# A change to a kernel

A Trainium2 kernel in raw Bass. Each change is traced through the code before it is run; then its result is given, and at the end why.

## The inputs

From the reference program:

~~~python
D_MODEL = 1024
BATCH = 1
SEQ = 512
DEPTH = 2
DEC_BATCH = 8
DEC_SEQ = 8
PAST_LEN = 2048
PAGE_SIZE = 128
HEAD_DIM = 64
N_MIXERS = 4
H_A = D_MODEL // (N_MIXERS * HEAD_DIM)
H_B = D_MODEL // (N_MIXERS * HEAD_DIM)
H_C = D_MODEL // (N_MIXERS * HEAD_DIM)
H_D = D_MODEL // (N_MIXERS * HEAD_DIM)
MIX_WIDTH = (H_A + H_B + H_C + H_D) * HEAD_DIM
DK_B = HEAD_DIM // 2
GLA_RANK = 16
GLA_TAU = 16.0
CHUNK = 64
Q_BLOCK = 128
ROPE_THETA = 500000.0
ROPE_DIMS = HEAD_DIM // 4
DILATIONS = ((128, 1), (512, 4), (2048, 16))
MAX_WINDOW = 2048
SB_BIAS_INIT = -6.0
D_FF = 2 * D_MODEL
EPS = 1e-6
PROJ_SIZES = (
    H_A * HEAD_DIM, H_A * HEAD_DIM, H_A * HEAD_DIM, H_A, H_A, H_A * HEAD_DIM,
    H_B * DK_B, H_B * DK_B, H_B * HEAD_DIM, H_B * HEAD_DIM, GLA_RANK,
    H_C * HEAD_DIM, H_C * HEAD_DIM, H_C * HEAD_DIM,
    H_D * HEAD_DIM, H_D * HEAD_DIM, H_D * HEAD_DIM,
)
N_IN = sum(PROJ_SIZES)
kernel_name = "hybrid_mlstm_gla_dilated_stickbreak_decoder_step"
~~~

The reference program's inputs, by name, type and shape:

~~~text
x_prompt: float32 [1, 512, 1024]
x_sample: float32 [8, 8, 1024]
cache_sb_k: float32 [2, 160, 128, 4, 64]
cache_sb_v: float32 [2, 160, 128, 4, 64]
page_table: int32 [8, 16]
cache_win_k: float32 [2, 8, 2048, 4, 64]
cache_win_v: float32 [2, 8, 2048, 4, 64]
state_mlstm_c: float32 [2, 8, 4, 64, 64]
state_mlstm_n: float32 [2, 8, 4, 64]
state_mlstm_m: float32 [2, 8, 4]
state_gla_s: float32 [2, 8, 4, 32, 64]
g_ffn1_pre: float32 [2, 1024]
w_ffn1_in: float32 [2, 1024, 4096]
w_ffn1_out: float32 [2, 2048, 1024]
g_ffn1_post: float32 [2, 1024]
g_mix_pre: float32 [2, 1024]
w_in: float32 [2, 1024, 3352]
b_ig: float32 [2, 4]
b_fg: float32 [2, 4]
g_head_a: float32 [2, 256]
w_gla_a2: float32 [2, 16, 128]
b_gla_a: float32 [2, 128]
g_head_b: float32 [2, 256]
b_sb: float32 [2, 4]
w_out: float32 [2, 1024, 1024]
g_mix_post: float32 [2, 1024]
g_ffn2_pre: float32 [2, 1024]
w_ffn2_in: float32 [2, 1024, 4096]
w_ffn2_out: float32 [2, 2048, 1024]
g_ffn2_post: float32 [2, 1024]
~~~

## The kernel

This version passes the check below. Parts that the changes do not touch are left out, as marked.

~~~python
from contextlib import ExitStack, contextmanager
import numpy as np
import concourse.bass as bass
from concourse import mybir
ALU = mybir.AluOpType
ACT = mybir.ActivationFunctionType
AX = mybir.AxisListType
F32 = mybir.dt.float32
I32 = mybir.dt.int32
F32R = mybir.dt.float32r
D_MODEL = 1024
SEQ = 512
DEPTH = 2
DEC_BATCH = 8
DEC_SEQ = 8
PAST_LEN = 2048
PAGE = 128
N_PAGES = PAST_LEN // PAGE
N_POOL = DEC_BATCH * N_PAGES * 5 // 4
HD = 64
H = 4
DK_B = HD // 2
RANK = 16
TAU = 16.0
CHUNK = 64
D_FF = 2 * D_MODEL
EPS = 1e-6
ROPE_HALF = HD // 8
THETA = 500000.0
DILATIONS = ((128, 1), (512, 4), (2048, 16))
NEG = -1e30
P = 128
KC = D_MODEL // P
W4 = H * HD
NS = DEC_BATCH * DEC_SEQ
NT = SEQ + NS
PT_TILES = SEQ // P
TILES = PT_TILES + 1
ROWS = [P] * PT_TILES + [NS]
HALF = NT // 2
FF = D_FF // P
SIZES = (W4, W4, W4, H, H, W4, H * DK_B, H * DK_B, W4, W4, RANK, W4, W4, W4, W4, W4, W4)
NAMES = ("aq", "ak", "av", "ai", "af", "ao", "bq", "bk", "bv", "bg", "blr", "cq", "ck", "cv", "dq", "dk", "dv")
COL = {n: sum(SIZES[:i]) for i, n in enumerate(NAMES)}
N_IN = sum(SIZES)
# ... lines 46 to 51 stand in the diff
    return slice(t * P, t * P + ROWS[t])
PARTS = ((slice(0, P), slice(0, PT_TILES)), (slice(0, NS), slice(PT_TILES, TILES)))
def constants():
    f = np.float32
    c = {}
    c["ident"] = np.eye(P, dtype=f)
    p = np.arange(P)
    u = np.arange(SEQ)
    def log_count(delta):
        n = sum(((delta >= 0) & (delta <= w) & (delta % d == 0)).astype(np.int64) for w, d in DILATIONS)
        return np.where(n > 0, np.log(np.maximum(n, 1)), NEG).astype(f)
    c["win_mask"] = log_count(p[:, None] + (SEQ - P) - u[None, :])
    c["strict_mask"] = np.where(p[:, None] > p[None, :], 0, NEG).astype(f)
    c["turned_mask"] = np.where(p[None, :] >= p[:, None], 0, NEG).astype(f)
    c["gla_mask"] = ((p[None, :] >= p[:, None]) & (p[None, :] // CHUNK == p[:, None] // CHUNK)).astype(f)
    s = np.arange(NS)
    same = s[:, None] // DEC_SEQ == s[None, :] // DEC_SEQ
    ok = same & (s[None, :] >= s[:, None])
    c["s_turned_mask"] = np.where(ok, 0, NEG).astype(f)
    c["s_gla_mask"] = ok.astype(f)
# ... lines 72 to 81 stand in the diff
    mine = (g[:, None, None] * SG + rs[None, :, None]) == (s // DEC_SEQ)[None, None, :]
    delta = (rq[:, None] - (s % DEC_SEQ)[None, :])[None]
    c["s_win_new"] = np.where(mine, log_count(delta), NEG).astype(f).transpose(1, 0, 2).copy()
    c["s_sb_new"] = np.where(mine & (delta > 0), 0, NEG).astype(f).transpose(1, 0, 2).copy()
    c["head_cols"] = np.repeat((rh[:, None] == np.arange(H)[None, :]), HD, axis=1).astype(f)
    c["gather_rows"] = ((rs * DEC_SEQ + rq)[:, None] == np.arange(SG * DEC_SEQ)[None, :]).astype(f)
    c["pair_head"] = np.stack([(np.arange(H)[None, :] == 2 * pr + (p // HD)[:, None]) for pr in range(2)],
                              1).astype(f)
    c["bias_rows"] = (np.arange(H)[:, None] == rh[None, :]).astype(f)
    c["head_rows"] = np.repeat(np.eye(H, dtype=f)[:, :, None], P, axis=2)
    first = (np.arange(NT) >= SEQ) & ((np.arange(NT) - SEQ) % DEC_SEQ == 0)
    c["keep_a"] = np.repeat(np.where(first, 0, 1)[None], H, 0).astype(f)
    c["cut_a"] = np.repeat(np.where(first, NEG, 0)[None], H, 0).astype(f)
    start = first | ((np.arange(NT) < SEQ) & (np.arange(NT) % CHUNK == 0))
    c["keep_b"] = np.repeat(np.where(start, 0, 1)[None], P, 0).astype(f)
    q = np.arange(DEC_BATCH // 2)
    req = 2 * q[None, :] + (p // HD)[:, None]
    c["pair_tokens"] = (req[:, :, None] == (s // DEC_SEQ)[None, None, :]).astype(f)
    c["pair_last"] = ((req.T[None] * DEC_SEQ + DEC_SEQ - 1) == s[:, None, None]).astype(f)
    c["token_request"] = ((s // DEC_SEQ)[:, None] == np.arange(DEC_BATCH)[None, :]).astype(f)
    c["request_tokens"] = np.repeat(c["token_request"].T[None], P, 0).copy()
    c["gla_head"] = ((p // DK_B)[:, None] == np.arange(H)[None, :]).astype(f)
    c["gla_cols"] = np.repeat(c["gla_head"], HD, axis=1)
    inv = np.float32(THETA) ** (-np.arange(ROPE_HALF, dtype=f) / np.float32(ROPE_HALF))
    pos = np.concatenate([np.arange(SEQ), PAST_LEN + np.arange(NS) % DEC_SEQ, np.zeros(P - NS)]).astype(f)
    ang = (pos[:, None] * inv[None, :].astype(f)).astype(f)
    for name, fn in (("cos", np.cos), ("sin", np.sin)):
        c[name] = fn(ang).astype(f).reshape(TILES, P, ROPE_HALF).transpose(1, 0, 2).copy()
    return c
RESIDENT = ("ident",)
@contextmanager
def stage(nc, name, sems):
    with ExitStack() as st:
        S = dict(**{s: st.enter_context(nc.semaphore(f"{name}_{s}")) for s in sems.split()})
        st2 = ExitStack()
        def sb(n, shape, dt=F32):
            return st.enter_context(nc.sbuf_tensor(f"{name}_{n}", shape, dt))
        with st2:
            block = st2.enter_context(nc.Block())
# ... lines 121 to 128 left out
def stepper(eng, sem):
    n = [0]
    def step(ins):
        n[0] += 1
        ins.then_inc(sem, 1)
        eng.wait_ge(sem, n[0])
# ... lines 135 to 161 left out
PRE_SEMS = "pre_gain_loaded squares_done rms_done inv_done normed turned h_hi h_lo "
# ... lines 163 to 171 left out
def pre_scalar(act, E, S, B):
    for t, r in enumerate(ROWS):
# ... lines 174 to 184 left out
def pre_vector(dve, E, S, B):
    dve.wait_ge(S["rms_done"], 1)
    dve.reciprocal(B["inv"][:, :], B["rms"][:, :]).then_inc(S["inv_done"], 1)
    dve.wait_ge(S["inv_done"], 1)
# ... lines 189 to 201 left out
def pre_tensor(pe, E, S, B):
    for t, r in enumerate(ROWS):
# ... lines 204 to 216 left out
def post_sync(sp, S, W, w, l, nk, base):
    wv = w[bass.ds(l, 1)].rearrange("o (k p) n -> p (o k) n", p=P)
    for q, (h, k) in enumerate(post_chunks(nk)):
# ... lines 220 to 226 left out
def post_tensor(pe, E, S, W, a_hi, a_lo, nk, base):
    for q, (h, k) in enumerate(post_chunks(nk)):
# ... lines 229 to 231 left out
        for kk in range(4):
            for t, r in enumerate(ROWS):
# ... lines 234 to 254 left out
def post_wait(eng, S, h, t, nk, base):
    if t < TILES - 1:
        eng.wait_ge(S["half_done"], (TILES - 1) * h + t + 1)
    else:
        eng.wait_ge(S["chunk_done"], base + (h + 1) * nk // 4)
def post_scalar(act, E, S, W, y, scratch, rms, nk, base, weight):
# ... lines 261 to 268 left out
    for t, r in enumerate(ROWS):
# ... lines 270 to 276 left out
def post_vector(dve, E, S, W, y, gain, rms, inv, nk, base):
# ... lines 278 to 286 left out
    for t, r in enumerate(ROWS):
# ... lines 288 to 290 left out
    for t, r in enumerate(ROWS):
# ... lines 292 to 390 left out
BLOCKS = (
# ... lines 392 to 404 left out
def project(nc, E, M, l, g_pre, w_in, O):
# ... lines 406 to 408 left out
    with stage(nc, "pr", sems) as (S, sb, block):
# ... lines 410 to 412 left out
        units = []
        for b, (kind, parts) in enumerate(BLOCKS):
            if kind == "turned":
                width = sum(n for _, _, n in parts)
                units += [(b, kind, m, half) for m in range(width // P) for half in range(2)]
                if b == 1:
                    units += [(b, "gates", 0, half) for half in range(2)]
            else:
                units += [(b, kind, t, 0) for t in range(TILES)]
        first_tile = {0: AQ, 1: BQ, 2: DQ}
        numbers = [[n for n, u in enumerate(units) if u[0] == b] for b in range(len(BLOCKS))]
        chunks = 2 * len(BLOCKS)
        @block.sync
        def _(sp):
            sp.dma_start(B["gain"][:], layer_row(g_pre, l)).then_inc(S["pre_gain_loaded"], 16)
            for b, (kind, parts) in enumerate(BLOCKS):
                for hc in range(2):
# ... lines 430 to 434 left out
                    if b == 1:
                        (at, src, width), = parts
                        sp.dma_start(dst[:, :, at:at + width], w_v[:, cs, src:src + width]).then_inc(raw_sem(S, hc), 16)
# ... lines 438 to 441 left out
                    else:
                        if len(parts) == 1:
                            (at, src, width), = parts
                            parts = ((at, src, width // 2), (at + width // 2, src + width // 2, width // 2))
                        for at, src, width in parts:
                            sp.dma_start(dst[:, :, at:at + width], w_v[:, cs, src:src + width]).then_inc(
                                raw_sem(S, hc), 16)
            sp.wait_ge(S["act_out"], (len(units) + 1) // 2)
            sp.wait_ge(S["dve_out"], len(units) // 2)
            n = 0
            for src, pn, sn in ((M["DKV"][:, :, 0:W4], "p_sb_k", "s_sb_k"), (M["DKV"][:, :, W4:], "p_sb_v", "s_sb_v"),
# ... lines 453 to 455 left out
                sp.dma_start(po, src[:, 0:PT_TILES, :]).then_inc(S["stored"], 16)
                sp.dma_start(so, src[:NS, PT_TILES, :]).then_inc(S["stored"], 16)
                n += 2
            sp.wait_ge(S["stored"], 16 * n)
        def raw_count(n):
            return 16 * sum(4 if b == 1 else 2 for b in range(n // 2 + 1))
        @block.tensor
        def _(pe):
            pre_tensor(pe, E, S, B)
            for n in range(chunks):
# ... lines 466 to 468 left out
                for u in numbers[b]:
                    _, kind, m, half = units[u]
# ... lines 471 to 473 left out
                    for c in range(KH):
                        cc = KH * hc + c
                        if kind == "rows":
                            out = E["ps"][:ROWS[m], u % 8, 0:512]
                            ops = (B["hi"][:, cc, tok(m)], B["lo"][:, cc, tok(m)], hi[:, c, :], lo[:, c, :])
                        else:
                            cols = slice(m * P, (m + 1) * P)
                            if kind == "gates":
# ... lines 482 to 488 left out
        def unit_wait(eng, u):
            b = units[u][0]
            if u == numbers[b][-1]:
                eng.wait_ge(S["chunk_done"], 2 * b + 2)
            else:
                eng.wait_ge(S["unit_done"], u + 1 - b)
        def copies(n):
            b, kind, m, half = units[n]
            hs = slice(half * HALF, (half + 1) * HALF)
            bank = E["ps"][:, n % 8, :]
            if kind == "turned":
# ... lines 500 to 502 left out
            if kind == "gates":
# ... lines 504 to 514 left out
        def _(act):
# ... lines 516 to 519 left out
            for n in range(2, chunks + 2):
                if n < chunks:
# ... lines 522 to 524 left out
                if n % 2 == 1:
                    for u in numbers[(n - 2) // 2]:
                        if u % 2 == 0:
                            unit_wait(act, u)
                            for out, src, scale in copies(u):
                                ins = act.activation(out, src, ACT.Copy, scale=scale)
                            ins.then_inc(S["act_out"], 1)
        @block.vector
        def _(dve):
# ... lines 534 to 537 left out
            for n in range(2, chunks + 2):
                if n < chunks:
                    split_vector(dve, S, W, n % 2, n)
                if n % 2 == 1:
                    for u in numbers[(n - 2) // 2]:
                        if u % 2 == 1:
                            unit_wait(dve, u)
                            for out, src, scale in copies(u):
                                if scale == 1.0:
                                    ins = dve.tensor_copy(out, src)
                                else:
                                    ins = dve.tensor_scalar(out, src, scale, None, ALU.mult)
# ... lines 550 to 575 left out
def head_tensor(pe, E, S, h, bank):
    pe.wait_ge(S["head_gated"], len(PARTS))
    for t, r in enumerate(ROWS):
# ... lines 579 to 584 left out
def head_scalar_out(act, E, M, S, chunk, bank):
    for t, r in enumerate(ROWS):
# ... lines 587 to 592 left out
def mlstm(nc, E, M, l, I, O, C):
# ... lines 594 to 598 left out
    with stage(nc, "ml", sems) as (S, sb, block):
# ... lines 600 to 613 left out
        c0 = sb("c0", [P, 4, H, HD + 1])
# ... lines 615 to 642 left out
        np_ = sb("np", [H, HD])
# ... lines 644 to 649 left out
        def _(sp):
# ... lines 651 to 663 left out
            for j in range(2):
                for h in range(H):
                    sp.dma_start(c0[j * HD:(j + 1) * HD, :, h, 0:HD], cv[j, h]).then_inc(S["state"], 16)
# ... lines 667 to 677 left out
            for j in range(2):
                for h in range(H):
                    sp.dma_start(cw[j, h], c0[j * HD:(j + 1) * HD, :, h, 0:HD]).then_inc(S["stored"], 16)
# ... lines 681 to 688 left out
        units = [(h, c) for h in range(H) for c in range(TILES)]
# ... lines 690 to 694 left out
        def _(dve):
# ... lines 696 to 726 left out
            step(dve.tensor_copy(c0[:, :, :, HD], ps[:, 7, 16:32].rearrange("p (q h) -> p q h", q=4)))
# ... lines 728 to 743 left out
            for u, (h, c) in enumerate(units):
# ... lines 745 to 753 left out
            for h in range(H):
                dve.wait_ge(S["out_copied"], H)
                dve.tensor_tensor(c0[:, :, h, :], c0[:, :, h, :],
# ... lines 757 to 759 left out
                dve.tensor_tensor(c0[:, :, h, :], c0[:, :, h, :],
                                  ps[:, h % 2, 0:4 * (HD + 1)].rearrange("p (q e) -> p q e", q=4), ALU.add).then_inc(S["s_state_added"], 1)
            for rs, ts in PARTS:
# ... lines 763 to 767 left out
                for h in range(H):
                    nt = ts.stop - ts.start
                    step(dve.tensor_tensor(hA[rs, ts, h * HD:(h + 1) * HD], oc[rs, h, ts, 0:HD],
                                           den2[rs, ts, h].unsqueeze(2).to_broadcast([rs.stop, nt, HD]), ALU.mult))
            dve.wait_ge(S["gains"], 16)
            dve.wait_ge(S["gate_done"], 2)
            for rs, ts in PARTS:
                nt = ts.stop - ts.start
                step(dve.tensor_tensor(M["AO"][rs, ts, :], M["AO"][rs, ts, :],
                                       gain[rs].unsqueeze(1).to_broadcast([rs.stop, nt, W4]), ALU.mult))
            head_vector(dve, S, HB, hA, M["AO"])
        @block.scalar
        def _(act):
# ... lines 781 to 791 left out
            for u, (h, c) in enumerate(units):
# ... lines 793 to 813 left out
        def _(pe):
            pe.wait_ge(S["exps_done"], 3)
            n = TILES * H
            for k, row in enumerate((wrow, ws, em)):
                for t, r in enumerate(ROWS):
# ... lines 819 to 829 left out
            def scores(u):
                h, c = units[u]
# ... lines 832 to 842 left out
            def outputs(u):
                h, c = units[u]
# ... lines 845 to 854 left out
                else:
# ... lines 856 to 858 left out
                    for q in range(4):
                        mm = pe.matmul(out, qm[:, h, q, :], c0[:, q, h, :], start=False, stop=(q == 3),
# ... lines 861 to 863 left out
            for u in range(len(units) + 1):
                if u < len(units):
# ... lines 866 to 875 left out
            pe.wait_ge(S["weights_done"], len(units))
# ... lines 877 to 888 left out
            pe.transpose(ps[:4 * H, 4, P:2 * P], c0[:, :, :, HD].rearrange("p q h -> p (q h)"), E["ident"][:]).then_inc(S["n_turned"], 1)
            head_tensor(pe, E, S, hA, 2)
def gla(nc, E, M, l, I, O, C):
# ... lines 892 to 896 left out
    with stage(nc, "gl", sems) as (S, sb, block):
# ... lines 898 to 930 left out
        def chunks(x):
# ... lines 932 to 956 left out
        def _(dve):
# ... lines 958 to 972 left out
            for v, mv, rv, size in ((chunks(bsum)[0], chunks(mid)[0], chunks(rest)[0], CHUNK),
                                    (chunks(bsum)[1], chunks(mid)[1], chunks(rest)[1], DEC_SEQ)):
# ... lines 975 to 979 left out
            for n, (dst, x, e) in enumerate(((qi, BQ, y), (qq, BQ, e1), (kk, BK, mid), (kd, BK, rest))):
# ... lines 981 to 992 left out
            for t, r in enumerate(ROWS):
# ... lines 994 to 1024 left out
            for rs, ts in PARTS:
                nt = ts.stop - ts.start
                step(dve.tensor_tensor(M["BVG"][rs, ts, W4:], M["BVG"][rs, ts, W4:],
                                       gain[rs].unsqueeze(1).to_broadcast([rs.stop, nt, W4]), ALU.mult))
# ... lines 1029 to 1031 left out
        def _(act):
# ... lines 1033 to 1047 left out
            for t, r in enumerate(ROWS):
# ... lines 1049 to 1053 left out
        def _(pe):
# ... lines 1055 to 1071 left out
            for t, r in enumerate(ROWS):
# ... lines 1073 to 1112 left out
def rotary(nc, E, M, l, O, C):
    with stage(nc, "ro", "consts dve_step turned_q turned_k act_out dve_out stored rotated") as (S, sb, block):
# ... lines 1115 to 1128 left out
        def _(dve):
            step = stepper(dve, S["dve_step"])
            dve.wait_ge(S["consts"], 32)
            for rs, ts in PARTS:
                for t in range(ts.start, ts.stop):
# ... lines 1134 to 1136 left out
                    for k, (x, f) in enumerate(((x1, cos), (x2, sin), (x1, sin), (x2, cos))):
# ... lines 1138 to 1171 left out
def prompt_attention(nc, E, M, l, kind, qT, kT, v, chunk, I, C):
    sems = ("consts scores_done z_ready maxima negated sums_done inverse act_step dve_step scanned a_ready "
            "turned pt_act pt_dve out_done out_copied")
    window = kind == "window"
    with stage(nc, "pw" if window else "pd", sems) as (S, sb, block):
        ps = E["ps"]
        mask = sb("mask", [P, SEQ if window else P])
# ... lines 1179 to 1185 left out
        n_in = 1 if window else 2
        @block.sync
        def _(sp):
            sp.dma_start(mask[:], C["win_mask" if window else "strict_mask"]).then_inc(S["consts"], 16)
            if not window:
# ... lines 1191 to 1224 left out
        def _(dve):
# ... lines 1226 to 1228 left out
            for i in range(PT_TILES):
# ... lines 1230 to 1233 left out
                if window:
# ... lines 1235 to 1238 left out
                    dve.tensor_scalar(mx[:], mx[:], -1.0, None, ALU.mult).then_inc(S["negated"], 1)
# ... lines 1240 to 1248 left out
                                      ALU.add).then_inc(S["maxima"], 1)
                    dve.wait_ge(S["maxima"], i + 1)
                    dve.wait_ge(S["act_step"], 3 * (i + 1))
                    step(dve.scalar_tensor_tensor(f[:, :, 0:w], z[:, :, 0:w], 0.0, f[:, :, 0:w], ALU.max, ALU.add))
                    for h in range(H):
                        step(dve.tensor_tensor_scan(f[:, h, 0:w][:, ::-1], ones[:, 0:w], f[:, h, 0:w][:, ::-1], 0.0,
                                                    ALU.mult, ALU.add))
                    dve.tensor_tensor(z[:, :, 0:w], z[:, :, 0:w], f[:, :, 0:w], ALU.subtract).then_inc(S["scanned"], 1)
                for h in range(1, H, 2):
                    n = H * i + h
                    dve.wait_ge(S["turned"], n + 1)
                    if n >= 2:
                        dve.wait_ge(S["out_done"], n - 1)
                    dve.tensor_copy(pT[:, 1, 0:w], ps[:, 5, 0:w]).then_inc(S["pt_dve"], 1)
        @block.scalar
        def _(act):
            for i in range(PT_TILES):
                w = (i + 1) * P
                if window:
                    act.wait_ge(S["negated"], i + 1)
                    for h in range(H):
                        act.activation(z[:, h, 0:w], z[:, h, 0:w], ACT.Exp, bias=mx[:, h:h + 1],
                                       accum_out=total[:, h:h + 1]).then_inc(S["sums_done"], 1)
                else:
                    act.wait_ge(S["maxima"], i + 1)
                    act.activation(f[:, :, 0:w], z[:, :, 0:w], ACT.Abs).then_inc(S["act_step"], 1)
                    act.wait_ge(S["act_step"], 3 * i + 1)
                    act.activation(f[:, :, 0:w], f[:, :, 0:w], ACT.Exp, scale=-1.0).then_inc(S["act_step"], 1)
                    act.wait_ge(S["act_step"], 3 * i + 2)
                    act.activation(f[:, :, 0:w], f[:, :, 0:w], ACT.Ln, bias=1.0).then_inc(S["act_step"], 1)
                    act.wait_ge(S["scanned"], i + 1)
                    act.activation(z[:, :, 0:w], z[:, :, 0:w], ACT.Exp).then_inc(S["a_ready"], 1)
                for h in range(0, H, 2):
                    n = H * i + h
                    act.wait_ge(S["turned"], n + 1)
                    if n >= 2:
                        act.wait_ge(S["out_done"], n - 1)
                    act.activation(pT[:, 0, 0:w], ps[:, 4, 0:w], ACT.Copy).then_inc(S["pt_act"], 1)
                for pair in range(2):
# ... lines 1288 to 1294 stand in the diff
    DQT, DKT = M["TR"][:, DQ:DQ + 2, :], M["TR"][:, DK:DK + 2, :]
# ... lines 1296 to 1306 stand in the diff
            chunk0 += len(cks) + 1
    NP_ = len(passes)
    units = [(p, k, j, q["chunks"][k][1]) for p, q in enumerate(passes) for k, j in q["units"]]
    ORDER = []
    for p in range(NP_ + 2):
        if p < NP_:
            ORDER.append(("keys", p))
        if p == 0:
            continue
        if p >= 2:
            ORDER.append(("gather", p - 2))
        if p - 1 < NP_:
            ORDER.append(("values", p - 1))
    def pt_before(p, odd):
        return sum((q["NC"] + 1 + (0 if odd else 1)) // 2 for q in passes[:p])
    sems = ("consts bias_loaded k0 k1 k2 k3 v0 v1 v2 v3 spread q_ready bias_turned bias_ready turned kt_act kt_dve "
            "scores_done z_ready maxed negated abs_done exp_done ln_done f_done sum_done scanned a_ready inv_done "
            "pt_turned pt_act pt_dve out_units out_done rows_ready gathered out_copied ones_ready")
    with stage(nc, "sa", sems) as (S, sb, block):
        ksem, vsem = (S["k0"], S["k1"], S["k2"], S["k3"]), (S["v0"], S["v1"], S["v2"], S["v3"])
        kn = sb("kn", [P, SLOTS, UT, W4])
        vn = sb("vn", [P, SLOTS, UT, W4])
        kt = sb("kt", [P, 2, 2, UT * P])
        z = sb("z", [P, 2, MAXK + NS])
        f = sb("f", [P, MAXK + NS])
        one = sb("one", [P, 1])
        win_mask = sb("win_mask", [P, WIN_TILES * P])
        pT = sb("pT", [P, 2, UT * P])
        new_mask = sb("new_mask", [P, 2, GROUPS, NS])
        head_cols = sb("head_cols", [P, W4])
        gather = sb("gather", [P, SG * DEC_SEQ])
        pair_head = sb("pair_head", [P, 2, H])
        bias_rows = sb("bias_rows", [H, P])
        b = sb("b", [H, 1])
        bcol = sb("bcol", [P, 1])
        qb = sb("qb", [P, NP_, 2, SG, H, DEC_SEQ])
        mx = sb("mx", [P, NP_])
        total = sb("total", [P, NP_])
        rows = sb("rows", [P, W4])
        def load_unit(eng, values, n):
            p, k, j, nt = units[n]
            q = passes[p]
            buf, sem = (vn, vsem[n % SLOTS]) if values else (kn, ksem[n % SLOTS])
            c0, _ = q["chunks"][k]
# ... lines 1351 to 1363 stand in the diff
                _, pages = nc.values_load_multi_w_load_instructions(
                    E["pages"][0:1, at:at + nt], engines=(eng.engine,), min_val=0, max_val=N_POOL - 1,
                    skip_runtime_bounds_check_because="the page table numbers pages of the pool")
# ... lines 1367 to 1374 stand in the diff
                             (gather[:], "gather_rows"), (pair_head[:], "pair_head"), (bias_rows[:], "bias_rows"),
                             (win_mask[:], "s_win_mask")):
                sp.dma_start(dst, C[src]).then_inc(S["consts"], 16)
            sp.dma_start(b[:], layer_col(I["b_sb"], l)).then_inc(S["bias_loaded"], 16)
            nc.disable_value_cache = True
            for n in range(SLOTS):
                load_unit(sp, False, n)
            for n in range(SLOTS):
                load_unit(sp, True, n)
            for what, p in ORDER:
                if what == "gather":
                    continue
                q = passes[p]
                for n in range(q["unit0"], q["unit0"] + len(q["units"])):
                    if n + SLOTS < len(units):
                        sp.wait_ge(S["turned"] if what == "keys" else S["out_units"], n + 1)
                        load_unit(sp, what == "values", n + SLOTS)
            nc.disable_value_cache = False
        @block.tensor
        def _(pe):
            pe.wait_ge(S["consts"], 16 * 7)
            pe.wait_ge(S["bias_loaded"], 16)
            pe.matmul(ps[:, 7, 0:1], bias_rows[:], b[:], start=True, stop=True).then_inc(S["bias_turned"], 1)
            def turn(n):
                arrived(pe, ksem, n)
                if n >= 2:
                    pe.wait_ge(S["kt_act"], n - 1)
                    pe.wait_ge(S["kt_dve"], n - 1)
                for pair in range(2):
                    for i in range(units[n][3]):
                        mm = pe.transpose(ps[:, 2 * (n % 2) + pair, i * P:(i + 1) * P],
                                          kn[:, n % SLOTS, i, pair * P:(pair + 1) * P], E["ident"][:])
                mm.then_inc(S["turned"], 1)
            def scores(n):
                p, k, j, nt = units[n]
                kc = passes[p]["chunk0"] + k
                pe.wait_ge(S["kt_act"], n + 1)
                pe.wait_ge(S["kt_dve"], n + 1)
                if j == 0 and kc >= 2:
                    pe.wait_ge(S["z_ready"], kc - 1)
                for pair in range(2):
                    mm = pe.matmul(ps[32 * j:32 * j + 32, 4 + kc % 2, 0:nt * P],
                                   qb[:, p, pair, j].rearrange("p h q -> p (h q)"), kt[:, n % 2, pair, 0:nt * P],
                                   start=(pair == 0), stop=(pair == 1), tile_position=(0, 32 * j))
                mm.then_inc(S["scores_done"], 1)
            def keys(p):
                q = passes[p]
                first, last = q["unit0"], q["unit0"] + len(q["units"])
# ... lines 1423 to 1429 left out
                kT = M["CKT"] if q["window"] else DKT
# ... lines 1431 to 1437 left out
            def values(p):
                q = passes[p]
                NC = q["NC"]
                pe.wait_ge(S["a_ready"], p + 1)
                def turn_p(k):
                    c0, nt = q["chunks"][k] if k < NC else (q["keys"] // P, 1)
                    if k >= 2:
                        pe.wait_ge(S["pt_act"] if k % 2 == 0 else S["pt_dve"], pt_before(p, k % 2) + (k - 2) // 2 + 1)
                    for i in range(nt):
                        cs = slice((c0 + i) * P, (c0 + i) * P + (P if k < NC else NS))
# ... lines 1448 to 1453 left out
                for k in range(NC):
                    turn_p(k + 1)
                    pe.wait_ge(S["pt_act"] if k % 2 == 0 else S["pt_dve"], pt_before(p, k % 2) + k // 2 + 1)
                    for j in range(SG):
                        n = q["unit0"] + SG * k + j
                        arrived(pe, vsem, n)
                        for i in range(units[n][3]):
                            mm = pe.matmul(ps[32 * j:32 * j + 32, 6, 0:W4],
                                           pT[:, k % 2, i * P + 32 * j:i * P + 32 * j + 32], vn[:, n % SLOTS, i, :],
                                           start=(k == 0 and i == 0), stop=False, skip_group_check=True,
                                           tile_position=(0, 32 * j))
                        mm.then_inc(S["out_units"], 1)
                pe.wait_ge(S["pt_act"] if NC % 2 == 0 else S["pt_dve"], pt_before(p, NC % 2) + NC // 2 + 1)
                v_new = M["CV"][:NS, PT_TILES, :] if q["window"] else M["DKV"][:NS, PT_TILES, W4:]
                pe.matmul(ps[:, 6, 0:W4], pT[:NS, NC % 2, 0:P], v_new, start=False, stop=True,
                          skip_group_check=True).then_inc(S["out_done"], 1)
            def gather_rows(p):
                pe.wait_ge(S["rows_ready"], p + 1)
                if p >= 1:
                    pe.wait_ge(S["out_copied"], p)
                for pair in range(2):
                    mm = pe.matmul(ps[:, 7, pair * 32:pair * 32 + 32], rows[:, pair * P:(pair + 1) * P], gather[:],
                                   start=True, stop=True)
                mm.then_inc(S["gathered"], 1)
            for what, p in ORDER:
                if what == "keys":
                    keys(p)
                elif what == "values":
                    values(p)
                else:
                    gather_rows(p)
        def spread_over(steps, n_units, first):
            at = {}
            for i, s in enumerate(steps):
                at.setdefault(min(first + 2 * i, n_units - 1), []).append(s)
            return at
        @block.scalar
        def _(act):
            act.preload_act_table_set("natural_log_exp_and_others")
# ... lines 1493 to 1499 stand in the diff
                def abs_():
                    act.wait_ge(S["z_ready"], q["chunk0"] + q["NC"] + 1)
                    if s > 1:
                        act.wait_ge(S["scanned"], s - 1)
                    act.activation(fp, zp, ACT.Abs).then_inc(S["abs_done"], 1)
                def exp_():
                    act.wait_ge(S["abs_done"], s)
                    act.activation(fp, fp, ACT.Exp, scale=-1.0).then_inc(S["exp_done"], 1)
                def ln_():
                    act.wait_ge(S["exp_done"], s)
                    act.activation(fp, fp, ACT.Ln, bias=1.0).then_inc(S["ln_done"], 1)
                def last():
                    act.wait_ge(S["scanned"], s)
                    act.activation(zp, zp, ACT.Exp).then_inc(S["a_ready"], 1)
                return [exp_window] if q["window"] else [abs_, exp_, ln_, lambda: None, lambda: None, last]
            def keys(p):
                q = passes[p]
                before = spread_over(weigh(p - 1), len(q["units"]), 1) if p >= 1 else {}
                for x in range(len(q["units"])):
                    n = q["unit0"] + x
                    w = units[n][3] * P
                    act.wait_ge(S["turned"], n + 1)
                    if n >= 2:
                        act.wait_ge(S["scores_done"], n - 1 + sum(r["unit0"] + len(r["units"]) <= n - 2 for r in passes))
                    act.activation(kt[:, n % 2, 0, 0:w], ps[:, 2 * (n % 2), 0:w], ACT.Copy).then_inc(S["kt_act"], 1)
                    for step in before.get(x, ()):
                        step()
            def values(p):
                q = passes[p]
                NC = q["NC"]
                if p == NP_ - 1:
                    for step in weigh(p):
                        step()
                for k in range(0, NC + 1, 2):
                    w, r = (q["chunks"][k][1] * P, P) if k < NC else (P, NS)
                    act.wait_ge(S["pt_turned"], q["chunk0"] + k + 1)
                    if k >= 2:
                        act.wait_ge(S["out_units"], q["unit0"] + SG * (k - 1))
                    elif p >= 1:
                        act.wait_ge(S["out_done"], p)
                    act.activation(pT[:r, 0, 0:w], ps[:r, 0, 0:w], ACT.Copy).then_inc(S["pt_act"], 1)
            for what, p in ORDER:
# ... lines 1542 to 1545 left out
                else:
                    q = passes[p]
                    chunk, at = (4 if q["window"] else 6), SEQ + SG * DEC_SEQ * q["g"]
                    act.wait_ge(S["gathered"], p + 1)
                    act.activation(M["mixT"][:, chunk:chunk + 2, at:at + SG * DEC_SEQ],
                                   ps[:, 7, 0:64].rearrange("p (k t) -> p k t", k=2), ACT.Copy).then_inc(S["out_copied"], 1)
        @block.vector
        def _(dve):
            dve.memset(one[:], 1.0).then_inc(S["ones_ready"], 1)
            dve.wait_ge(S["consts"], 16 * 7)
            for p, q in enumerate(passes):
                qT = M["CQT"] if q["window"] else DQT
                for pair in range(2):
                    qv = qT[:, pair, SEQ + 32 * q["g"]:SEQ + 32 * q["g"] + 32].rearrange("p (s q) -> p s q", q=DEC_SEQ)
                    for h in range(H):
                        ins = dve.tensor_scalar(qb[:, p, pair, :, h, :], qv, pair_head[:, pair, h:h + 1], None, ALU.mult)
                        ins.then_inc(S["q_ready"] if h == H - 1 else S["spread"], 1)
            dve.wait_ge(S["bias_turned"], 1)
            dve.tensor_copy(bcol[:], ps[:, 7, 0:1]).then_inc(S["bias_ready"], 1)
            dve.wait_ge(S["bias_ready"], 1)
            dve.wait_ge(S["ones_ready"], 1)
            dve.wait_ge(S["spread"], 2 * (H - 1) * NP_)
            def take(p, k):
                q = passes[p]
                NC, kc = q["NC"], q["chunk0"] + k
                dve.wait_ge(S["scores_done"], q["unit0"] + p + (SG * (k + 1) if k < NC else SG * NC + 1))
                if p >= 2 and k == 0:
                    dve.wait_ge(S["pt_turned"], passes[p - 2]["chunk0"] + passes[p - 2]["NC"] + 1)
                if k == NC:
                    cs = slice(q["keys"], q["keys"] + NS)
                    mk = new_mask[:, 0 if q["window"] else 1, q["g"], :]
                else:
                    cs = slice(q["chunks"][k][0] * P, (q["chunks"][k][0] + q["chunks"][k][1]) * P)
                    mk = win_mask[:, cs] if q["window"] else None
                src, dst = ps[:, 4 + kc % 2, 0:cs.stop - cs.start], z[:, p % 2, cs]
                if q["window"]:
                    ins = dve.tensor_tensor(dst, src, mk, ALU.add)
                elif k == NC:
                    ins = dve.scalar_tensor_tensor(dst, src, bcol[:, 0:1], mk, ALU.add, ALU.add)
                else:
                    ins = dve.tensor_scalar(dst, src, bcol[:, 0:1], None, ALU.add)
                ins.then_inc(S["z_ready"], 1)
# ... lines 1588 to 1594 stand in the diff
                    dve.wait_ge(S["maxed"], p + 1)
                    dve.tensor_scalar(mx[:, p:p + 1], mx[:, p:p + 1], -1.0, None, ALU.mult).then_inc(S["negated"], 1)
                def softplus():
                    dve.wait_ge(S["ln_done"], s)
                    dve.scalar_tensor_tensor(fp, zp, 0.0, fp, ALU.max, ALU.add).then_inc(S["f_done"], 1)
                def sums():
                    dve.wait_ge(S["f_done"], s)
                    dve.tensor_tensor_scan(fp[:, ::-1], one[:, 0:1].to_broadcast([P, q["keys"] + NS]), fp[:, ::-1], 0.0,
                                           ALU.mult, ALU.add).then_inc(S["sum_done"], 1)
                    dve.wait_ge(S["sum_done"], s)
                    dve.tensor_tensor(zp, zp, fp, ALU.subtract).then_inc(S["scanned"], 1)
                return [maximum] if q["window"] else [lambda: None, lambda: None, softplus, sums]
            def keys(p):
                q = passes[p]
                before = spread_over(weigh(p - 1), len(q["units"]), 0 if passes[p - 1]["window"] else 3) if p >= 1 else {}
                for x, (k, j) in enumerate(q["units"]):
                    n = q["unit0"] + x
                    w = units[n][3] * P
                    dve.wait_ge(S["turned"], n + 1)
                    if n >= 2:
                        dve.wait_ge(S["scores_done"], n - 1 + sum(r["unit0"] + len(r["units"]) <= n - 2 for r in passes))
                    dve.tensor_copy(kt[:, n % 2, 1, 0:w], ps[:, 2 * (n % 2) + 1, 0:w]).then_inc(S["kt_dve"], 1)
                    if j == 1 and k >= 1:
                        take(p, k - 1)
                    for step in before.get(x, ()):
                        step()
                take(p, q["NC"] - 1)
                take(p, q["NC"])
            def values(p):
                q = passes[p]
                NC = q["NC"]
                if p == NP_ - 1:
                    for step in weigh(p):
                        step()
                for k in range(1, NC + 1, 2):
                    w, r = (q["chunks"][k][1] * P, P) if k < NC else (P, NS)
                    dve.wait_ge(S["pt_turned"], q["chunk0"] + k + 1)
                    if k >= 2:
                        dve.wait_ge(S["out_units"], q["unit0"] + SG * (k - 1))
                    elif p >= 1:
                        dve.wait_ge(S["out_done"], p)
                    dve.tensor_copy(pT[:r, 1, 0:w], ps[:r, 1, 0:w]).then_inc(S["pt_dve"], 1)
                dve.wait_ge(S["out_done"], p + 1)
                if p >= 1:
                    dve.wait_ge(S["gathered"], p)
                if q["window"]:
                    dve.wait_ge(S["a_ready"], p + 1)
                    dve.reciprocal(total[:, p:p + 1], total[:, p:p + 1]).then_inc(S["inv_done"], 1)
                    dve.wait_ge(S["inv_done"], p + 1)
                    dve.scalar_tensor_tensor(rows[:], ps[:, 6, 0:W4], total[:, p:p + 1], head_cols[:], ALU.mult,
                                             ALU.mult).then_inc(S["rows_ready"], 1)
                else:
                    dve.tensor_tensor(rows[:], ps[:, 6, 0:W4], head_cols[:], ALU.mult).then_inc(S["rows_ready"], 1)
            for what, p in ORDER:
                if what == "keys":
                    keys(p)
                elif what == "values":
                    values(p)
def output(nc, E, M, l, I):
    with stage(nc, "ou", POST_SEMS + WEIGHT_SEMS + "mix_hi mix_lo") as (S, sb, block):
        W = weight_buffers(sb)
        hi = sb("mix_hi", [P, KC, NT], F32R)
        lo = sb("mix_lo", [P, KC, NT], F32R)
        gain = sb("gain", [P, D_MODEL])
        rms = sb("rms", [P, TILES])
        inv = sb("inv", [P, TILES])
        y = M["TR"][:].rearrange("p m n -> p (m n)")[:, 0:2 * TILES * 512].rearrange("p (h n) -> p h n", h=2)
        y_scratch = W["raw"][:, 0, 0:D_MODEL]
        @block.sync
        def _(sp):
            sp.dma_start(gain[:], layer_row(I["g_mix_post"], l)).then_inc(S["post_gain_loaded"], 16)
            post_sync(sp, S, W, I["w_out"], l, KC, 0)
        @block.tensor
        def _(pe):
            pe.wait_ge(S["mix_lo"], KC)
            post_tensor(pe, E, S, W, hi, lo, KC, 0)
        @block.scalar
        def _(act):
            split_scalar(act, S, W, 0, 0, 0, False)
            split_scalar(act, S, W, 1, 1, 0, False)
            for c in range(KC):
                act.activation(hi[:, c], M["mixT"][:, c], ACT.Copy).then_inc(S["mix_hi"], 1)
            post_scalar(act, E, S, W, y, y_scratch, rms, KC, 0, 1.0)
        @block.vector
        def _(dve):
            split_vector(dve, S, W, 0, 0)
            split_vector(dve, S, W, 1, 1)
            for c in range(KC):
                dve.wait_ge(S["mix_hi"], c + 1)
                dve.tensor_tensor(lo[:, c], M["mixT"][:, c], hi[:, c].bitcast(F32), ALU.subtract).then_inc(S["mix_lo"], 1)
            post_vector(dve, E, S, W, y, gain, rms, inv, KC, 0)
def mixing(nc, E, l, I, O, C):
    with ExitStack() as ctx:
# ... lines 1688 to 1701 left out
        prompt_attention(nc, E, M, l, "window", M["CQT"], M["CKT"], M["CV"], 4, I, C)
        prompt_attention(nc, E, M, l, "stick", DQT, DKT, M["DKV"][:, :, W4:], 6, I, C)
        sample_attention(nc, E, M, l, I, C)
        output(nc, E, M, l, I)
def program(nc, I, O, C):
    with ExitStack() as ctx:
        def sb(n, shape, dt=F32):
            return ctx.enter_context(nc.sbuf_tensor(n, shape, dt))
        E = dict(
            x=sb("x", [P, TILES, D_MODEL]),
            ident=sb("ident", [P, P]), sumsq=sb("sumsq", [P, TILES]), eps=sb("eps", [P, 2]),
            pages=sb("pages", [1, DEC_BATCH * N_PAGES], I32),
# ... lines 1714 to 1753 left out
def kernel(**inputs):
# ... lines 1755 to 1758 left out
    for name in INPUTS:
        a = np.ascontiguousarray(inputs[name])
        arrays[f"in_{name}"] = a
        I[name] = nc.dram_tensor(f"in_{name}", a.shape, mybir.dt.from_np(a.dtype), kind="ExternalInput").ap()
    for name, a in constants().items():
        arrays[f"const_{name}"] = a
        C[name] = nc.dram_tensor(f"const_{name}", a.shape, F32, kind="ExternalInput").ap()
    for name, shape in OUTPUTS.items():
        O[name] = nc.dram_tensor(f"out_{name}", shape, F32, kind="ExternalOutput").ap()
# ... lines 1768 to 1770 left out
~~~

## The check

Each version is built for the chip and then run in the instruction-level simulator with its race detector on. The run must end, and the outputs must be finite and agree with the reference within bounds. A version can fail by a data race, a semaphore race, a deadlock, NaN or inf, wrong values, a read of memory that it has not written, or a refusal by the build. The simulator fills memory that was never written with NaN and refuses most reads of bytes that still belong to an earlier tile. The race detector takes semaphore waits and drains, with what follows from them, as order. Queue order serves between TensorE's matmuls and transposes, except in the row-tile case below; on another engine it does not order a compute instruction's write after an earlier compute instruction's read, whatever the distance. It also counts as data races, when nothing orders them, two engines on one PSUM bank and 32-partition quadrant, reads included; two matmuls from different row tiles of one tiling mode into one bank and quadrant; and two Pool instructions in which different Q7 cores both read or both write the same 16 partitions, the cores being counted from each operand's start partition. A wait on an engine's compute instruction covers its earlier compute instructions. Most reads of SBUF or PSUM bytes last written under another tensor's name are refused, padding included.

## Change 1, to the kernel above

~~~diff
--- before.py
+++ after.py
@@ -46,6 +46,7 @@
 NEAR = DILATIONS[1][0]
 FAR_TILES = (PAST_LEN - NEAR) // (2 * P)
 WIN_TILES = FAR_TILES + NEAR // P
+UT = 4
 SG = 4
 GROUPS = DEC_BATCH // SG
 def tok(t):
@@ -72,10 +73,13 @@
     rs, rh, rq = p // (H * DEC_SEQ), p // DEC_SEQ % H, p % DEC_SEQ
     row = np.zeros((P, WIN_TILES * P), f)
     for t in range(WIN_TILES):
+        c0 = t // UT * UT
+        nt = min(UT, WIN_TILES - c0)
+        far = max(0, min(FAR_TILES - c0, nt))
         if t < FAR_TILES:
-            pos = t * 2 * P + (np.arange(P) // 8) * 16 + np.arange(P) % 8
+            pos = c0 * 2 * P + p // (8 // far) * 16 + p % (8 // far) * far + (t - c0)
         else:
-            pos = PAST_LEN - NEAR + (t - FAR_TILES) * P + np.arange(P)
+            pos = PAST_LEN - NEAR + (c0 + far - FAR_TILES) * P + p * (nt - far) + (t - c0 - far)
         row[:, t * P:(t + 1) * P] = log_count(PAST_LEN + rq[:, None] - pos[None, :])
     c["s_win_mask"] = row
     g = np.arange(GROUPS)
@@ -1288,7 +1292,6 @@
                     act.wait_ge(S["out_done"], H * i + 2 * pair + 2)
                     act.activation(M["mixT"][:, chunk + pair, i * P:(i + 1) * P], ps[:, 6 + pair, 0:P],
                                    ACT.Copy).then_inc(S["out_copied"], 1)
-UT = 4
 SLOTS = 4
 def sample_attention(nc, E, M, l, I, C):
     ps = E["ps"]
@@ -1296,11 +1299,12 @@
     MAXK = N_PAGES * P
     passes = []
     unit0 = chunk0 = 0
-    for kind in ("window", "stick"):
-        tiles = WIN_TILES if kind == "window" else N_PAGES
-        cks = [(c, min(UT, tiles - c)) for c in range(0, tiles, UT)]
-        for g in range(GROUPS):
+    for g in range(GROUPS):
+        for kind in ("stick", "window"):
+            tiles = WIN_TILES if kind == "window" else N_PAGES
+            cks = [(c, min(UT, tiles - c)) for c in range(0, tiles, UT)]
             passes.append(dict(kind=kind, window=kind == "window", g=g, chunks=cks, unit0=unit0, chunk0=chunk0,
+                               sticks=g + 1,
                                keys=tiles * P, NC=len(cks),
                                units=[(k, j) for k in range(len(cks)) for j in range(SG)]))
             unit0 += SG * len(cks)
@@ -1351,13 +1355,15 @@
             if q["window"]:
                 cache = I["cache_win_v"] if values else I["cache_win_k"]
                 rows_ = cache[bass.ds(l, 1), SG * q["g"] + j].rearrange("o r n d -> (o r) (n d)")
-                for i, t in enumerate(range(c0, c0 + nt)):
-                    if t < FAR_TILES:
-                        src = rows_[t * 2 * P:(t + 1) * 2 * P, :].rearrange("(a b) x -> a b x", b=16)[:, 0:8, :]
-                    else:
-                        r0 = PAST_LEN - NEAR + (t - FAR_TILES) * P
-                        src = rows_[r0:r0 + P, :]
-                    eng.dma_start(buf[:, n % SLOTS, i, :], src).then_inc(sem, 16)
+                far = max(0, min(FAR_TILES - c0, nt))
+                if far:
+                    src = rows_[c0 * 2 * P:(c0 + far) * 2 * P, :].rearrange("(a b i) x -> a b (i x)", b=16 // far, i=far)
+                    eng.dma_start(buf[:, n % SLOTS, 0:far, :].rearrange("p i x -> p (i x)"),
+                                  src[:, 0:8 // far]).then_inc(sem, 16)
+                if far < nt:
+                    r0 = PAST_LEN - NEAR + (c0 + far - FAR_TILES) * P
+                    src = rows_[r0:r0 + (nt - far) * P, :].rearrange("(p i) x -> p (i x)", p=P)
+                    eng.dma_start(buf[:, n % SLOTS, far:nt, :].rearrange("p i x -> p (i x)"), src).then_inc(sem, 16)
             else:
                 cache = I["cache_sb_v"] if values else I["cache_sb_k"]
                 at = (SG * q["g"] + j) * N_PAGES + c0
@@ -1367,8 +1373,14 @@
                 for i, page in enumerate(pages):
                     src = cache[bass.ds(l, 1), bass.ds(page, 1)].rearrange("o q n h d -> (o q n) (h d)")
                     eng.dma_start(buf[:, n % SLOTS, i, :], src).then_inc(sem, 16)
+        def loads(n):
+            p, k, j, nt = units[n]
+            if not passes[p]["window"]:
+                return nt
+            c0, _ = passes[p]["chunks"][k]
+            return int(c0 < FAR_TILES) + int(c0 + nt > FAR_TILES)
         def arrived(eng, sems_, n):
-            eng.wait_ge(sems_[n % SLOTS], 16 * sum(units[x][3] for x in range(n % SLOTS, n + 1, SLOTS)))
+            eng.wait_ge(sems_[n % SLOTS], 16 * sum(loads(x) for x in range(n % SLOTS, n + 1, SLOTS)))
         @block.sync
         def _(sp):
             for dst, src in ((new_mask[:, 0], "s_win_new"), (new_mask[:, 1], "s_sb_new"), (head_cols[:], "head_cols"),
@@ -1493,7 +1505,7 @@
             def weigh(p):
                 q = passes[p]
                 zp, fp = z[:, p % 2, 0:q["keys"] + NS], f[:, 0:q["keys"] + NS]
-                s = p - GROUPS + 1
+                s = q["sticks"]
                 def exp_window():
                     act.wait_ge(S["negated"], p + 1)
                     act.activation(zp, zp, ACT.Exp, bias=mx[:, p:p + 1], accum_out=total[:, p:p + 1]).then_inc(S["a_ready"], 1)
@@ -1588,7 +1600,7 @@
             def weigh(p):
                 q = passes[p]
                 zp, fp = z[:, p % 2, 0:q["keys"] + NS], f[:, 0:q["keys"] + NS]
-                s = p - GROUPS + 1
+                s = q["sticks"]
                 def maximum():
                     dve.wait_ge(S["z_ready"], q["chunk0"] + q["NC"] + 1)
                     dve.tensor_reduce(mx[:, p:p + 1], zp, AX.X, ALU.max).then_inc(S["maxed"], 1)
~~~

### Trace

1. The diff, in order.
 - `UT = 4` moves to the top so that `constants()` can use it.
 - `s_win_mask` gets new `pos` formulas using `c0`, `nt`, `far`. Its shape stays [128, 1280].
 - `passes` is rebuilt: g outside, kind ("stick", "window") inside, plus a new field `sticks = g + 1`. This moves every p-indexed thing: `z[:, p % 2]`, `qb`, `mx`, `total`, and waits written with p.
 - `load_unit` loads window units with one far DMA and/or one near DMA into `kn`/`vn` slots, on k0..k3 and v0..v3.
 - `loads(n)` is new, and `arrived` sums it.
 - `s = q["sticks"]` replaces `s = p - GROUPS + 1` in both `weigh` functions (ACT and DVE).

2. Constants. NEAR = 512, FAR_TILES = (2048-512)/256 = 6, WIN_TILES = 6+4 = 10. Window chunks are (0,4), (4,4), (8,2); stick chunks are (0,4), (4,4), (8,4), (12,4). GROUPS = 2.

3. Does the mask agree with the new load order?
 - Chunk (0,4): far = min(6,4) = 4. The source is rows 0..1023 with b=4, i=4, so a=64; `src[:, 0:2]` gives 64*2 = 128 rows of 1024 elements. Partition p = 2a+b, element i lies at 16a+4b+i. The mask has `p // 2 * 16 + p % 2 * 4 + (t - c0)`, the same.
 - Chunk (4,4): far = 2. Rows 1024..1535, b=8, i=2, a=32, `0:4` gives 128. The position is 1024+16(p//4)+2(p%4)+i, equal to the mask. Near part: r0 = 1536+(4+2-6)*128 = 1536, 256 rows, position 1536+2p+i; the mask for t=6,7 gives 1536+2p+(t-6).
 - Chunk (8,2): far = 0, r0 = 1792, position 1792+2p+(t-8), again equal. The far branch of the mask, with `8 // far`, is entered only for t<6, where far is 4 or 2, so there is no division by zero.
 K and V share `load_unit`, so a permuted order is consistent between them.

4. Are the new DMA operands legal? The destination `buf[:, n % SLOTS, 0:far, :]` flattened is a contiguous 4 KiB (far=4) or 2 KiB run per partition, with partitions from dim 0 only. The source has 64*2*1024 = 131072 elements, as does the destination [128, 1024]. The removed lines also paired a three-dimensional source [16, 8, 256] with a [128, 256] destination. The source's `(i x)` merges because a whole row is x. The far and near ranges 0:2 and 2:4 of chunk (4,4) are disjoint, so the two DMAs do not overlap.

5. Do the DMA counts match? `loads` gives chunk 0: 1+0 = 1; chunk 4: 1+1 = 2; chunk 8: 0+1 = 1; stick: 4 pages, nt = 4. These are exactly the `then_inc(sem, 16)` calls made. `arrived` waits on the full sum per slot, and the next load in that slot waits for `turned` or `out_units` to reach n+1. Nothing short or long there.

6. New pass order: p0 = stick g0, units 0..15, chunk0 0; p1 = window g0, units 16..27, chunk0 5; p2 = stick g1, units 28..43, chunk0 9; p3 = window g1, units 44..55, chunk0 14. ORDER: keys0, keys1, values0, keys2, gather0, values1, keys3, gather1, values2, gather2, values3. The first unit now reads `E["pages"]` at once; its load lies in omitted lines and cannot be judged here.

7. Stick counters. `abs_done`, `exp_done`, `ln_done`, `f_done`, `sum_done`, `scanned` rise once per stick pass. s is 1 at p0 and 2 at p2, so the waits match. In keys(1), ACT runs abs, exp, ln at x = 1, 3, 5 and `last` at 11; DVE runs softplus at 7 and sums at 9. ln at 5 precedes softplus at 7, and `scanned` at 9 precedes `last` at 11: no cycle. `f` is used by stick passes only, and p2's abs waits `scanned` ≥ 1.

8. z buffers: p0 and p2 take z[0], p1 and p3 take z[1]. `take(p, 0)` for p≥2 waits for the last `pt_turned` of p-2, through `passes[p - 2]`, so reuse is ordered whatever the kind. `a_ready`, `rows_ready`, `out_done` rise in every pass, so p+1 suits them.

9. Which semaphores rise only in window passes yet are waited with p? `maxed`: `dve.tensor_reduce(mx[:, p:p + 1], ...).then_inc(S["maxed"], 1)` lives in `maximum`, returned only by `[maximum] if q["window"]`. It is followed by `dve.wait_ge(S["maxed"], p + 1)`. The old window passes were p = 0 and 1, so 1 and 2 were correct. Now the first window pass is p = 1.

10. Run it. DVE does keys(0), keys(1) with the weighing of p0, and values(0), a stick pass that needs neither `total` nor `inv_done`. Then keys(2): `weigh(1)` is window, so `spread_over([maximum], 16, 0)` puts `maximum` at x = 0. The reduce raises `maxed` from 0 to 1. DVE then waits for `maxed` ≥ 2. The only further increment is p3's reduce, later on this same DVE queue. DVE stands for ever.

11. The same fault repeats in `negated`: ACT's `exp_window` waits for p+1 = 2 while one window pass would give 1. `inv_done` in values(1) also waits 2 with one increment. Either alone would stop the kernel. With DVE stuck, `kt_dve` stops, PE cannot score unit 29, and everything behind waits.

12. Could anything earlier fail? Up to keys(2), x = 0, the PSUM use (banks 0-3 keys, 4/5 scores, 6 values, 7 bias) is indexed by n, kc and p without depending on kind. No printed line in p0's path lost a wait. Space is unchanged: no buffer grew.

13. Weighing: the mask, loads and stick counters are right, but the window counters still go by pass number. The stall on `maxed` is certain on every schedule and comes before any output of this stage is used. The forecast is a deadlock at the first window pass's maximum.

Verdict before the run: it deadlocks (chance of passing: 2 in 100).

### Result

The version deadlocked.

~~~text
DeadlockException: Deadlock detected!
simulate(): machine quiescent with 16 timeline(s) still parked — deadlock:
  Core 0: DVE waits for an instruction of its own.
  The program has branches, so an instruction said to be still to come may never run.
  Core 0: DVE is stuck at I-10406 (TensorScalarPtr, kernel.py:1608): sa_maxed (Sem102) is 1 and must be >= 2. DVE I-10404 (TensorReduce, kernel.py:1606) adds 1 on each pass of its loop, and DVE is stuck in that loop at I-10406; 1 more instruction would add to it.
  Core 0: PE is stuck at I-9362 (Matmult, kernel.py:1428): sa_kt_dve (Sem105) is 29 and must be >= 30. DVE I-10288 (TensorCopy, kernel.py:1628) adds 1 on each pass of its loop, and DVE is stuck in that loop at I-10406; 55 more instructions would add to it.
  Core 0: PL is stuck at I-10564 (EventSemaphore, just after kernel.py:131): barrier_Pool_Activation_PE_DVE_SP_gather (Sem96) is 0 and must be >= 4. SP I-1571 (Drain, just after kernel.py:229) adds 1 on each pass of its loop, and SP
~~~

## Trying a fix

Steps 9 to 11 found it: `sa_maxed` is 1 and must be >= 2, at kernel.py:1608 in p1; PE's `sa_kt_dve` wait, 29 against 30, follows. `maxed`, `negated` and `inv_done` need the window-pass count, `q["g"] + 1`; keeping the new pass order rules out restoring `p + 1`.

~~~diff
--- before.py
+++ after.py
@@ -1508,5 +1508,5 @@
                 s = q["sticks"]
                 def exp_window():
-                    act.wait_ge(S["negated"], p + 1)
+                    act.wait_ge(S["negated"], q["g"] + 1)
                     act.activation(zp, zp, ACT.Exp, bias=mx[:, p:p + 1], accum_out=total[:, p:p + 1]).then_inc(S["a_ready"], 1)
                 def abs_():
@@ -1605,5 +1605,5 @@
                     dve.wait_ge(S["z_ready"], q["chunk0"] + q["NC"] + 1)
                     dve.tensor_reduce(mx[:, p:p + 1], zp, AX.X, ALU.max).then_inc(S["maxed"], 1)
-                    dve.wait_ge(S["maxed"], p + 1)
+                    dve.wait_ge(S["maxed"], q["g"] + 1)
                     dve.tensor_scalar(mx[:, p:p + 1], mx[:, p:p + 1], -1.0, None, ALU.mult).then_inc(S["negated"], 1)
                 def softplus():
@@ -1653,5 +1653,5 @@
                     dve.wait_ge(S["a_ready"], p + 1)
                     dve.reciprocal(total[:, p:p + 1], total[:, p:p + 1]).then_inc(S["inv_done"], 1)
-                    dve.wait_ge(S["inv_done"], p + 1)
+                    dve.wait_ge(S["inv_done"], q["g"] + 1)
                     dve.scalar_tensor_tensor(rows[:], ps[:, 6, 0:W4], total[:, p:p + 1], head_cols[:], ALU.mult,
                                              ALU.mult).then_inc(S["rows_ready"], 1)
~~~

Window passes p1 and p3 have g 0 and 1, so the three waits become 1 and 2, exactly the counts that their own increments reach. `a_ready`, `rows_ready` and `out_done` rise in every pass and keep `p + 1`. No buffer or increment changes. The risk left is a wait in left-out lines that still goes by the old order, or a fault behind the stall; the printed bank, slot and `z` counts fit the new order. Chance of passing: 88 in 100.

The patched version passed the check.

The pass confirms that the three waits follow their increments. The patch cures the fault, adds no order and gives up nothing of the change. No run tested the `negated` or `inv_done` hunk alone, and the patched version was not run on a chip. The try's "rules out restoring `p + 1`" is false in its wording: `p + 1` was never removed, as the failing version still reads `dve.wait_ge(S["maxed"], p + 1)`.

## Why change 1 failed

A wait on a semaphore that only its own engine raises must be reachable by increments issued before it on that queue; the message and the code show this. Before the change, the window passes came first, so the pass number plus one equalled their count. The Trainium skill's page on debugging hangs lists unsatisfiable semaphore waits as a cause of hangs, so a chip would hang too (not run).

The trace in hindsight. The forecast was right. Steps 9 and 10 decided it, by asking which semaphores rise only in window passes and running `keys(2)` at x = 0.

Two lists are incomplete. Step 6 ends ORDER at "gather2, values3", but the loop runs to p = 5 and adds `gather` 3. Step 12 names banks 0-3 for keys alone, but the values part also uses banks 0 and 1, from which `ps[:r, 0, 0:w]` and `ps[:r, 1, 0:w]` are copied into `pT`. The forecast rested on neither.

The patched version keeps the new loads, mask and stick counters, and its pass bears out steps 3, 5 and 7 in the simulator. By the code, step 11's `negated` and `inv_done` faults hold too, since each semaphore rises once per window pass; no run met either by itself. Step 6 left the page table's load open because its lines are left out; the passing run raised no complaint about it.

To carry over. When passes of two kinds are reordered or interleaved, list each semaphore that only one kind increments, and check that every wait on it counts passes of that kind and not the overall pass number.
